# A change to a kernel

A Trainium2 kernel in raw Bass. Each change is traced through the code before it is run; then its result is given, and at the end why.

## The inputs

From the reference program:

~~~python
D_MODEL = 1024
BATCH = 1
SEQ = 256
DEPTH = 2
DEC_BATCH = 1
DEC_SEQ = 1024
PAST_LEN = 256
GRID_W = 64
EPS = 1e-6
ADA_CHUNKS = 6
DN_HEADS = 4
DN_DK = 128
DN_DV = 128
DN_CONV = 3
DN_CHUNK = 64
QK_WIDTH = DN_HEADS * DN_DK
V_WIDTH = DN_HEADS * DN_DV
POOL_WINDOWS = (2, 4, 8, 16)
POOL_GROUPS = 4
POOL_WIDTH = D_MODEL // 2
POOL_GW = POOL_WIDTH // POOL_GROUPS
OFF_Z = 2 * QK_WIDTH + V_WIDTH
OFF_AB = OFF_Z + V_WIDTH
OFF_POOL = OFF_AB + 4 * DN_HEADS
MIX0_IN = OFF_POOL + POOL_WIDTH
HY_WIDTH = D_MODEL
HY_ORDER = 2
HY_SHORT = 3
HY_EMB = 33
HY_BANDS = (HY_EMB - 1) // 2
HY_FFN = 64
HY_MAX_DECAY = math.log(1e-2) / 0.3
HY_MIN_DECAY = math.log(1e-2) / 1.5
FFN_HIDDEN = 2816
FFN_CONV = 3
kernel_name = 'hybrid_deltanet_pool_hyena_diffusion_step'
~~~

The reference program's inputs, by name, type and shape:

~~~text
x_prompt: float32 [1, 256, 1024]
x_sample: float32 [1, 1024, 1024]
state_l0_fwd: float32 [1, 4, 128, 128]
state_l0_bwd: float32 [1, 4, 128, 128]
c: float32 [1, 1024]
c_ctx: float32 [1024]
l0_ada_w: float32 [1024, 6144]
l0_ada_b: float32 [6144]
l0_norm1: float32 [1024]
l0_w_in: float32 [1024, 2576]
l0_dn_conv_w: float32 [3, 1536]
l0_dn_a_log: float32 [2, 4]
l0_dn_dt_bias: float32 [2, 4]
l0_dn_norm_w: float32 [128]
l0_pool_w: float32 [4, 128, 128]
l0_pool_scale: float32 [512]
l0_w_out: float32 [1024, 1024]
l0_norm2: float32 [1024]
l0_ffn_up: float32 [1024, 5632]
l0_ffn_conv_w: float32 [3, 3, 2816]
l0_ffn_conv_b: float32 [2816]
l0_ffn_down: float32 [2816, 1024]
l1_ada_w: float32 [1024, 6144]
l1_ada_b: float32 [6144]
l1_norm1: float32 [1024]
l1_w_in: float32 [1024, 3072]
l1_hy_short_w: float32 [3, 3072]
l1_hy_short_b: float32 [3072]
l1_hy_w1: float32 [33, 64]
l1_hy_b1: float32 [64]
l1_hy_w2: float32 [64, 64]
l1_hy_b2: float32 [64]
l1_hy_w3: float32 [64, 64]
l1_hy_b3: float32 [64]
l1_hy_w4: float32 [64, 4096]
l1_hy_freq: float32 [64]
l1_hy_bias: float32 [2, 1024]
l1_w_out: float32 [1024, 1024]
l1_norm2: float32 [1024]
l1_ffn_up: float32 [1024, 5632]
l1_ffn_conv_w: float32 [3, 3, 2816]
l1_ffn_conv_b: float32 [2816]
l1_ffn_down: float32 [2816, 1024]
final_norm: float32 [1024]
~~~

## The kernel

This version passes the check below. Parts that the changes do not touch are left out, as marked.

~~~python
import math
from contextlib import ExitStack
import concourse.bass as bass
import numpy as np
from concourse import mybir
F32 = mybir.dt.float32
F32R = mybir.dt.float32r
ALU = mybir.AluOpType
ACT = mybir.ActivationFunctionType
P = 128
D = 1024
KD = D // P
NS, NP_ = 1024, 256
N = NS + NP_
# ... lines 15 to 18 left out
HEADS = 4
# ... lines 20 to 46 left out
def constants():
    i = np.arange(P)
    r, c = i[:, None], i[None, :]
    sq = np.zeros((P, 8, P))
# ... lines 51 to 63 left out
    inv = np.zeros((4, N))
    for g, w in enumerate(WINDOWS):
        for a, n, _ in GROUPS:
# ... lines 67 to 81 left out
    lo, hi = math.log(1e-2) / 1.5, math.log(1e-2) / 0.3
# ... lines 83 to 116 left out
class Steps:
    def __init__(self, sem, names, rounds=1, before=0):
        self.sem, self.names, self.rounds, self.before = sem, list(names), rounds, before
# ... lines 120 to 122 left out
    def at(self, step, round_=0):
        return self.before + round_ * len(self.names) + self.index[step] + 1
    def end(self):
        return self.before + self.rounds * len(self.names)
    def did(self, step, round_=0):
        self.made += 1
        assert self.before + self.made == self.at(step, round_), (self.names, step, round_, self.made)
        return self.sem, 1
def build(nc, A, OUT):
    with ExitStack() as ctx:
        def sem(name):
            return ctx.enter_context(nc.semaphore(name))
        pieces = []
        PS = ctx.enter_context(nc.psum_tensor("PS", [P, 8, 512], F32))
        PSF = PS[:, :, :].rearrange("p b n -> p (b n)")
        class Region:
            def __init__(self, a, b):
                self.a, self.b = a, b
            def take(self, *shape, dtype=F32):
                n = math.prod(shape)
                self.a = -(-self.a // 8) * 8
                assert self.a + n <= self.b, (self.a, n, self.b)
                pieces.append(nc.alloc_sbuf_tensor_at(f"piece{len(pieces)}", [P, n], dtype, offset=BASE + 4 * self.a))
                v = pieces[-1][:, :]
                self.a += n
                if len(shape) == 2:
                    v = v.rearrange("p (a b) -> p a b", b=shape[1])
                if len(shape) == 3:
                    v = v.rearrange("p (a b c) -> p a b c", b=shape[1], c=shape[2])
                return v
            def half(self, *shape):
                v = self.take(*shape, dtype=F32R)
                return v, v.bitcast(F32)
        XT_AT, HT_AT, FIX_AT, W_AT = 0, KD * N, 3 * KD * N, 3 * KD * N + 1400
        XT = Region(XT_AT, HT_AT).take(KD, N)
        hr = Region(HT_AT, FIX_AT)
        (HH, HH32), (HL, HL32) = hr.half(KD, N), hr.half(KD, N)
# ... lines 160 to 162 left out
        ones = fix.take(P)
        MOD = fix.take(2, 48, 2)
        SCALE_A = fix.take(5, KD, 2)
        eps = fix.take(1)
# ... lines 167 to 169 left out
        def vec(name, i=0, n=1):
            return VC[:, VCOL[name] + i:VCOL[name] + i + n]
        def psum(bank, n):
            return PSF[:, bank * 512:bank * 512 + n]
# ... lines 174 to 179 left out
        def steps(name, names, rounds=1):
            handle, before = used.get(name) or (sem(name), 0)
            s = Steps(handle, names, rounds, before)
            used[name] = handle, s.end()
            everything.append(s)
            return s
# ... lines 186 to 190 left out
            def at(self, k):
                return self.sem, self.before + 16 * k
        def ended(eng, *which):
            for s in which:
                eng.wait_ge(s.sem, s.end())
# ... lines 196 to 239 left out
        def _(ve):
            ve.memset(VR, 0.0).then_inc(*ve0.did("zero_rows"))
            ve.memset(eps, EPS).then_inc(*ve0.did("eps"))
# ... lines 243 to 245 left out
            ve.wait_ge(ac0.sem, ac0.at("hi"))
            ve.tensor_tensor(CH[:, :, 2:4], CS, CH32[:, :, 0:2], ALU.subtract).then_inc(*ve00.did("lo"))
        @program("ac")
        def _(ac):
# ... lines 250 to 256 left out
            ac.activation(CH[:, :, 0:2], CS, ACT.Copy).then_inc(*ac0.did("hi"))
        def load_x(r, slots, pairs):
# ... lines 259 to 267 left out
                    eng.wait_ge(pe.sem, pe.at("hi", t - slots))
# ... lines 269 to 279 left out
            def low_channels(eng, t):
                eng.wait_ge(pe.sem, pe.at("lo", t))
                eng.tensor_copy(XT[:, 0:4, t * P:(t + 1) * P], PS[:, bank(t), :].rearrange("p (k t) -> p k t", t=P)).then_inc(*ve.did("lo", t))
            def high_channels(eng, t):
                eng.wait_ge(pe.sem, pe.at("hi", t))
                eng.activation(XT[:, 4:8, t * P:(t + 1) * P], PS[:, bank(t) + 1, :].rearrange("p (k t) -> p k t", t=P), ACT.Copy).then_inc(*ac.did("hi", t))
# ... lines 286 to 315 left out
        def _(ac):
            for n in range(NA):
# ... lines 318 to 320 left out
                ac.activation(AHI[n % 2][0], AW[n % RAWS], ACT.Copy).then_inc(*acA.did("hi", n))
# ... lines 322 to 324 left out
        def _(pe):
            pe.wait_ge(ve00.sem, ve00.at("lo"))
            for n in range(NA + 1):
                if n < NT:
                    x_turn(pe, n)
                if n < NA:
# ... lines 331 to 333 left out
                    for k in range(KD):
                        for w_n, w in enumerate((AHI, ALO)):
                            m = pe.matmul(PS[0:4, 2 + n % 2, :], CH[:, k, :], w[n % 2][0][:, k, :], start=k == 0 and w_n == 0, stop=k == KD - 1 and w_n == 1)
                    m.then_inc(*peA.did("rows", n))
                if n:
                    pe.wait_ge(veR.sem, veR.at("rows", n - 1))
                    for j in range(4):
                        c = (4 * (n - 1) + j) * 4
                        m = pe.transpose(PS[:, 4, c:c + 4], AR[(n - 1) % 2][0:4, j * P:(j + 1) * P], ident[0:4, 0:4])
                    m.then_inc(*peT0.did("turn", n - 1))
        @program("ve")
        def _(ve):
            for n in range(NA + 1):
                if n < NA:
                    ve.wait_ge(acA.sem, acA.at("hi", n))
# ... lines 349 to 351 left out
                if n:
# ... lines 353 to 355 left out
                    ve.tensor_copy(AR[(n - 1) % 2][0:4, :], PS[0:4, 2 + (n - 1) % 2, :]).then_inc(*veR.did("rows", n - 1))
                if 1 <= n <= NT:
                    x_low(ve, n - 1)
            ve.wait_ge(peT0.sem, peT0.end())
            ve.wait_ge(ac0.sem, ac0.at("cols1"))
            for layer in range(2):
                two = PS[:, 4, 192 * layer:192 * layer + 192].rearrange("p (m h j) -> p m h j", h=2, j=2)
                ve.tensor_tensor(MOD[:, layer], two[:, :, 0, :], bcast(vec(f"l{layer}_ada_b", 0, 48), 2), ALU.add).then_inc(*veM.did(f"hi{layer}"))
            ve.wait_ge(veM.sem, veM.at("hi1"))
            for layer in range(2):
                two = PS[:, 4, 192 * layer:192 * layer + 192].rearrange("p (m h j) -> p m h j", h=2, j=2)
# ... lines 367 to 374 left out
            for i in range(4):
                layer, second = divmod(i, 2)
                ve.tensor_tensor(SCALE_A[:, i], SCALE_A[:, i], bcast(vec(f"l{layer}_norm{second + 1}", 0, 8), 2),
                                 ALU.mult).then_inc(*veM.did(f"scale{i}"))
            ve.tensor_copy(SCALE_A[:, 4], bcast(vec("final_norm", 0, 8), 2)).then_inc(*veM.did("scale4"))
        prev = [pe0, ve0, ve00, ac0, peA, peT0, acA, veL, veR, veM] + x_steps
        LO_ON_VE = (2, 5, 7)
        def norm(prev, which, shift, early):
            r = Region(W_AT, W_AT + 7 * N)
            SQ = [r.take(N) for _ in range(2)]
            T = [r.take(N) for _ in range(4)]
            RS = r.take(N)
            ac = steps("ac_norm", ["sq"], KD)
            ac2 = steps("ac_norm_r", ["root"])
            ac3 = steps("ac_norm_m", sum([[f"s{k}", f"p{k}"] + ([] if k in LO_ON_VE else [f"hi{k}"]) for k in range(KD)], []))
            pe = steps("pe_norm", ["sum"], KD)
            ve = steps("ve_norm_r", ["inv"])
# ... lines 392 to 401 left out
            def _(eng):
                ended(eng, *prev)
                for k in range(KD):
                    eng.wait_ge(ac.sem, ac.at("sq", k))
                    for b, (a, n) in enumerate(CHUNKS):
                        m = eng.matmul(PS[:, b, 0:n], ones, SQ[k % 2][:, a:a + n], start=k == 0, stop=k == KD - 1)
                    m.then_inc(*pe.did("sum", k))
            @program("ac")
            def _(eng):
                ended(eng, *prev)
                for k in range(KD):
                    if k >= 2:
                        eng.wait_ge(pe.sem, pe.at("sum", k - 2))
                    eng.activation(SQ[k % 2], XT[:, k, :], ACT.Square).then_inc(*ac.did("sq", k))
                eng.wait_ge(pe.sem, pe.end())
                eng.activation(RS, psum(0, N), ACT.Sqrt, scale=1.0 / D, bias=eps).then_inc(*ac2.did("root"))
                early["ac"](eng)
                for k in range(KD):
                    eng.wait_ge(ve2.sem, ve2.at(f"p{k}"))
                    for (a, n, j), g in zip(GROUPS, "sp"):
                        dst = (HH[:, k] if k in LO_ON_VE else T[k % 4])[:, a:a + n]
                        eng.activation(dst, T[k % 4][:, a:a + n], ACT.Identity, bias=shift(k, j)).then_inc(*ac3.did(f"{g}{k}"))
                    if k not in LO_ON_VE:
                        eng.wait_ge(ac3.sem, ac3.at(f"p{k}"))
                        eng.activation(HH[:, k, :], T[k % 4], ACT.Copy).then_inc(*ac3.did(f"hi{k}"))
            @program("ve")
            def _(eng):
                eng.wait_ge(ac2.sem, ac2.at("root"))
                eng.reciprocal(RS, RS).then_inc(*ve.did("inv"))
                eng.wait_ge(ve.sem, ve.at("inv"))
# ... lines 432 to 450 left out
        def weight_ring(region, count):
# ... lines 452 to 454 left out
            class Ring:
# ... lines 456 to 462 left out
                        eng.wait_ge(self.ac.sem, self.ac.at("hi", i - 2))
# ... lines 464 to 466 left out
                def hi(self, eng, i, n=1024):
# ... lines 468 to 472 left out
                    eng.activation(HI[i % 2][0][:, 0:n], RAW[i % 2][:, 0:n], ACT.Copy).then_inc(*self.ac.did("hi", i))
# ... lines 474 to 476 left out
                    eng.wait_ge(self.ac.sem, self.ac.at("hi", i))
# ... lines 478 to 484 left out
        def product(eng, bank, weights, halves_of, first, last):
            wh, wl = weights
            xh, xl = halves_of
            for n_, (w, x) in enumerate(((wh, xh), (wh, xl), (wl, xh))):
                for b, (a, n) in enumerate(CHUNKS):
                    m = eng.matmul(PS[:, bank + b, 0:n], w, x[:, a:a + n], start=first and n_ == 0, stop=last and n_ == 2)
# ... lines 491 to 493 left out
        def mixer_even(before_norm, prev, h_ready, early):
            x_r = Region(XT_AT, HT_AT)
            PO, KT = x_r.take(HEADS, N), x_r.take(HEADS, N)
            r = Region(W_AT, ARENA)
            QT, VT = r.take(HEADS, N), r.take(HEADS, N)
            late = Region(r.a, r.a + 8712)
            ring_at = Region(r.a, r.a + 6144)
            r.a += 6144
            PADN = N + 4
            PAD, CV = r.take(PADN), r.take(PADN)
            POW, ABW = r.take(4, P), r.take(KD, 16)
            ABS, GG, BT, TA = r.take(NT, 16), r.take(NT, 8), r.take(NT, 8), r.take(NT, 8)
            DTB, ALOG = r.take(8), r.take(8)
            ABH, ABL = r.half(KD, 16), r.half(KD, 16)
            SQM, LVM = late.take(6, P), late.take(2, LEVELS, P)
            OT = Region(XT_AT, HT_AT).take(HEADS, N)
            top = Region(W_AT, W_AT + 2 * HEADS * N)
# ... lines 511 to 519 stand in the diff
            tiles = [("pool", g, POOL_AT + g * P) for g in range(4)]
            for kind, at in (("k", 512), ("q", 0), ("v", 1024), ("z", 1536)):
                tiles += [(kind, g, at + g * P) for g in range(HEADS)]
            n_t = len(tiles)
# ... lines 524 to 529 stand in the diff
            acB, poB = steps("ac_abw", ["hi"]), steps("po_abw", ["lo"])
            peAB = steps("pe_ab", ["ab"])
            ac = steps("ac_in0", ["s", "p"], n_t)
            acS = steps("ac_silu0", ["s", "p"], 12)
            veZ = steps("ve_zero0", ["pad", "upad"])
            ve_names, doubled = [], {}
            for g, w in enumerate(WINDOWS):
                doubled[g] = int(math.log2(w))
                ve_names += [f"pool{g}.d{i}" for i in range(doubled[g])] + [f"pool{g}.m{j}" for j in "sp"] + [f"pool{g}.u{j}" for j in "sp"]
# ... lines 539 to 541 left out
            def _(eng):
                ended(eng, *before_norm)
                for i, (kind, g, at) in enumerate(tiles):
                    ring.load(eng, i, w_in[:, :, at:at + P], (KD, P))
                    if i == 1:
                        ended(eng, *prev)
                        eng.dma_start(POW, A["l0_pool_w"].rearrange("g i o -> i g o")).then_inc(s_small, 16)
# ... lines 549 to 553 left out
                            eng.wait_ge(ve.sem, ve.at(f"pool{i - 2}.mp"))
                        eng.dma_start(INV, A["k_inv"][i - 1, :].partition_broadcast(P)).then_inc(s_inv, 16)
                for g in range(HEADS):
                    eng.wait_ge(ac.sem, ac.at("p", n_t - HEADS + g))
                    eng.dma_start(z_dram[g], (PAD, CV)[g % 2][:, 0:N]).then_inc(s_z[g % 2], 16)
            @program("pe")
            def _(eng):
                for i in range(n_t):
# ... lines 562 to 567 stand in the diff
                            h_ready(eng, k)
# ... lines 569 to 574 stand in the diff
                            m = eng.matmul(PS[:, 6, c * 16:(c + 1) * 16], x[:, k, c * P:(c + 1) * P], w[0][:, k, :],
                                           start=k == 0 and n_ == 0, stop=k == KD - 1 and n_ == 2)
                m.then_inc(*peAB.did("ab"))
# ... lines 578 to 583 stand in the diff
            def _(eng):
# ... lines 585 to 590 stand in the diff
                    if kind == "z":
                        if g < 2:
                            eng.wait_ge(acS.sem, acS.end())
                        else:
                            eng.wait_ge(s_z[g % 2], 16)
                    if kind == "pool" and g:
                        eng.wait_ge(ve.sem, ve.at(f"pool{g - 1}.up"))
                    if 5 <= i < 16:
                        eng.wait_ge(ve.sem, ve.at(f"conv{i - 5}.2"))
                    for a, n, j in GROUPS:
                        src = PSF[:, 1536 * (i % 2) + a:1536 * (i % 2) + a + n]
                        if kind == "pool":
                            at = GAP + a + GAP * j
                            m = eng.activation(UPAD[:, at:at + n], src, ACT.Copy)
                        elif kind == "z":
                            m = eng.activation((PAD, CV)[g % 2][:, a:a + n], src, ACT.Silu)
                        else:
                            at = 1 + a + 2 * j
                            m = eng.activation(PAD[:, at:at + n], src, ACT.Copy)
                        m.then_inc(*ac.did("sp"[j], i))
# ... lines 611 to 616 stand in the diff
            @program("po")
            def _(eng):
                ended(eng, *prev)
                for i in range(n_t):
                    if i >= 2:
                        ring.lo(eng, i)
                    if i == 4:
                        eng.wait_ge(acB.sem, acB.end())
                        eng.tensor_tensor(ABL[0], ABW, ABH[1], ALU.subtract).then_inc(*poB.did("lo"))
            @program("ve")
            def _(eng):
                ended(eng, *prev)
                eng.memset(PAD, 0.0).then_inc(*veZ.did("pad"))
                eng.memset(UPAD, 0.0).then_inc(*veZ.did("upad"))
                for g, w in enumerate(WINDOWS):
# ... lines 632 to 644 left out
                    for a, n, j in GROUPS:
                        at = GAP + a + GAP * j
                        eng.tensor_tensor(PO[:, g, a:a + n], src[:, at - w // 2:at - w // 2 + n], INV[:, a:a + n], ALU.mult)\
                            .then_inc(*ve.did(f"pool{g}.m{'sp'[j]}"))
                    eng.wait_ge(ve.sem, ve.at(f"pool{g}.mp"))
                    for a, n, j in GROUPS:
                        at = GAP + a + GAP * j
                        eng.tensor_tensor(PO[:, g, a:a + n], PO[:, g, a:a + n], UPAD[:, at:at + n], ALU.subtract)\
                            .then_inc(*ve.did(f"pool{g}.u{'sp'[j]}"))
                for i in range(12):
                    kind, g, _ = tiles[4 + i]
                    eng.wait_ge(ac.sem, ac.at("p", 4 + i))
                    if i:
                        eng.wait_ge(acS.sem, acS.at("p", i - 1))
                    for k in range(3):
                        wcol = vec("l0_dn_conv_w", 12 * k + pos[kind] + g)
                        src, dst = PAD[:, k:k + PADN - 2], CV[:, 1:PADN - 1]
                        if k:
                            eng.wait_ge(ve.sem, ve.at(f"conv{i}.{k - 1}"))
                            m = eng.scalar_tensor_tensor(dst, src, wcol, dst, ALU.mult, ALU.add)
# ... lines 665 to 723 stand in the diff
                eng.tensor_copy(ABS.rearrange("p t c -> p (t c)"), PS[:, 6, 0:160]).then_inc(*veG.did("copy"))
                eng.wait_ge(veG.sem, veG.at("copy"))
# ... lines 726 to 737 stand in the diff
                eng.scalar_tensor_tensor(GG, GG, -1.0, over(ALOG, NT), ALU.mult, ALU.mult).then_inc(*veG.did("ga"))
                eng.tensor_scalar(BT, BT, 1.0, None, ALU.add).then_inc(*veG.did("one"))
                eng.wait_ge(veG.sem, veG.at("one"))
                eng.reciprocal(BT, BT).then_inc(*veG.did("beta"))
            @program("po")
            def _(eng):
# ... lines 744 to 750 stand in the diff
            B = [{nm: buf(nm) for nm in ("L", "M0", "M1", "X", "Y", "R", "QK", "QD", "KD", "VB", "VN", "S")} for _ in range(2)]
            C = [{nm: late.take(4) for nm in ("gc", "gl", "eg", "egl", "cd", "nb")} for _ in range(2)]
            IT = NT
            LV = range(1, LEVELS)
            pn = ["gb", "gc", "kk", "qk", "kt", "vt", "xt"]
            for v in LV:
                pn += [f"r{v}"] + ([f"q{v}"] if v < LEVELS - 1 else []) + [f"u{v}"]
            pn += ["ks", "vn", "o", "ds"]
# ... lines 759 to 767 left out
            def chunk(it, d):
                first, count = (0, NS // P) if it < NS // P else (NS // P, NP_ // P)
# ... lines 770 to 773 left out
            def bank(d, b):
                return PS[:, 4 * d + b, :].rearrange("p (h t) -> p h t", t=P)
# ... lines 776 to 778 left out
            def _(eng):
                ended(eng, *part2)
# ... lines 781 to 786 left out
                for d, name in enumerate(("new_f", "new_b")):
                    eng.wait_ge(ve_d[d].sem, ve_d[d].end())
# ... lines 789 to 791 left out
            def _(eng):
                ended(eng, *part2)
                eng.wait_ge(s_mask, 32)
                def heads(d, b, f):
                    for hd in range(HEADS):
                        m = f(bank(d, b)[:, hd, :], hd)
                    return m
                for it in range(IT):
                    for d in DIRS:
# ... lines 801 to 804 left out
                        eng.matmul(PS[:, 4 * d, :], ones, bf["R"].rearrange("p h t -> p (h t)"), start=True, stop=True).then_inc(*pe.did("gb", it))
                        eng.matmul(PS[:, 4 * d + 3, 0:4], SQM[:, d, :], GG[:, chunk(it, d), 4 * d:4 * d + 4], start=True, stop=True).then_inc(*pe.did("gc", it))
                        cs = cols(it, d)
                        heads(d, 1, lambda o, hd: eng.matmul(o, KT[:, hd, cs], KT[:, hd, cs], start=True, stop=True)).then_inc(*pe.did("kk", it))
                        heads(d, 2, lambda o, hd: eng.matmul(o, KT[:, hd, cs], QT[:, hd, cs], start=True, stop=True)).then_inc(*pe.did("qk", it))
                    for d in DIRS:
# ... lines 811 to 813 left out
                        heads(d, 3, lambda o, hd: eng.transpose(o, KT[:, hd, cs], ident)).then_inc(*pe.did("kt", it))
                        eng.wait_ge(ve.sem, ve.at("gl", it))
                        eng.wait_ge(ac.sem, ac.at("eq", it))
                        heads(d, 0, lambda o, hd: eng.transpose(o, VT[:, hd, cs], ident)).then_inc(*pe.did("vt", it))
# ... lines 818 to 837 left out
                    for d in DIRS:
# ... lines 839 to 844 left out
                        heads(d, 3, lambda o, hd: eng.matmul(o, KT[:, hd, cs], bf["S"][:, hd, :], start=True, stop=True)).then_inc(*pe.did("ks", it))
# ... lines 846 to 859 left out
            def _(eng):
                ended(eng, *part2)
# ... lines 862 to 864 left out
                for it in range(IT):
                    for d in DIRS:
                        ve, bf, cc, c = ve_d[d], B[d], C[d], chunk(it, d)
                        tt(d, it, "gu", bf["R"], over(SQM[:, d, :], HEADS), bcast(GG[:, c, 4 * d:4 * d + 4], P), ALU.mult)
                    for d in DIRS:
                        pe, ve, bf, cc, c = pe_d[d], ve_d[d], B[d], C[d], chunk(it, d)
                        eng.wait_ge(pe.sem, pe.at("gc", it))
                        eng.tensor_copy(cc["gc"], PS[:, 4 * d + 3, 0:4]).then_inc(*ve.did("gc", it))
# ... lines 873 to 875 left out
                        tt(d, it, "tb", bf["QK"], bf["L"], over(SQM[:, 3 + 2 * d, :], HEADS), ALU.add)
                        tt(d, it, "tc", bf["L"], bf["L"], over(SQM[:, 2 + 2 * d, :], HEADS), ALU.add)
                        tt(d, it, "gl", cc["gl"], bank(d, 0)[:, :, LAST[d]], cc["gc"], ALU.subtract)
                    for d in DIRS:
# ... lines 880 to 892 left out
                        tt(d, it, "x", bf["X"], over(ident, HEADS), bf["M0"], ALU.subtract)
# ... lines 894 to 911 left out
                    for d in DIRS:
# ... lines 913 to 923 left out
                        if it == NS // P - 1:
# ... lines 925 to 934 left out
            def _(eng):
                ended(eng, *part2)
                eng.wait_ge(s_mask, 32)
                for it in range(IT):
                    for d in DIRS:
# ... lines 940 to 942 left out
                        eng.activation(bf["L"], bf["L"], ACT.Exp, scale=-1.0).then_inc(*ac.did("ea", it))
# ... lines 944 to 947 left out
                    for d in DIRS:
                        pe, ac, bf = pe_d[d], ac_d[d], B[d]
                        eng.wait_ge(pe.sem, pe.at("xt", it))
                        eng.activation(bf["Y"], bank(d, 3), ACT.Copy).then_inc(*ac.did("y", it))
                    for v in LV:
                        for d in DIRS:
                            pe, ac, bf = pe_d[d], ac_d[d], B[d]
                            eng.wait_ge(pe.sem, pe.at(f"r{v}", it))
                            eng.activation(bf["R"], bank(d, 0), ACT.Copy).then_inc(*ac.did(f"r{v}", it))
                    for d in DIRS:
                        pe, ac, bf = pe_d[d], ac_d[d], B[d]
                        eng.wait_ge(pe.sem, pe.at("vn", it))
                        eng.activation(bf["VN"], bank(d, 0), ACT.Copy).then_inc(*ac.did("vn", it))
            @program("po")
            def _(eng):
                eng.wait_ge(s_mask, 32)
                for it in range(IT):
                    for d in DIRS:
# ... lines 966 to 969 left out
                        eng.tensor_tensor(bf["M0"], bf["L"], over(LVM[:, d, 0, :], HEADS), ALU.mult).then_inc(*po.did("lm0", it))
                    for d in DIRS:
                        ac, po, bf = ac_d[d], po_d[d], B[d]
                        eng.wait_ge(ac.sem, ac.at("eq", it))
                        eng.tensor_tensor(bf["QD"], bf["QD"], QT[:, :, cols(it, d)], ALU.mult).then_inc(*po.did("qd", it))
                    for v in LV:
                        for d in DIRS:
# ... lines 977 to 981 left out
                            eng.tensor_tensor(bf[f"M{v % 2}"], bf["L"], over(LVM[:, d, v, :], HEADS), ALU.mult).then_inc(*po.did(f"lm{v}", it))
# ... lines 983 to 998 left out
            def _(eng):
                for i in range(HEADS):
                    eng.wait_ge(acH.sem, acH.at("sq", i))
                    if i == 0:
                        ended(eng, *part3)
                    if i >= 2:
                        eng.wait_ge(acH.sem, acH.at("root", i - 2))
# ... lines 1006 to 1009 left out
            def _(eng):
                ended(eng, *part3)
                eng.wait_ge(s_new, 32)
                for i in range(HEADS):
                    if i >= 2:
                        eng.wait_ge(peH.sem, peH.at("t", i - 2))
                    eng.activation(SQ2[i % 2], OT[:, i, :], ACT.Square).then_inc(*acH.did("sq", i))
                    eng.wait_ge(peH.sem, peH.at("t", i))
                    if i >= 2:
                        eng.wait_ge(veH.sem, veH.at("mul", i - 2))
                    eng.activation(RB2[i % 2], psum(3 * (i % 2), N), ACT.Sqrt, bias=eps, scale=1.0 / P).then_inc(*acH.did("root", i))
                for i in range(HEADS):
                    eng.wait_ge(veH.sem, veH.at("gate", i))
                    eng.activation(HH[:, i, :], OT[:, i, :], ACT.Copy).then_inc(*acHi.did("hi", i))
            @program("ve")
            def _(eng):
                ended(eng, *part3)
                eng.wait_ge(s_zb, 16)
                for i in range(HEADS):
                    eng.wait_ge(acH.sem, acH.at("root", i))
                    eng.reciprocal(RB2[i % 2], RB2[i % 2]).then_inc(*veH.did("inv", i))
                    eng.wait_ge(veH.sem, veH.at("inv", i))
                    eng.tensor_tensor(OT[:, i, :], OT[:, i, :], RB2[i % 2], ALU.mult).then_inc(*veH.did("mul", i))
                    eng.wait_ge(veH.sem, veH.at("mul", i))
                    eng.scalar_tensor_tensor(OT[:, i, :], OT[:, i, :], vec("l0_dn_norm_w"), ZT[:, i, :], ALU.mult, ALU.mult).then_inc(*veH.did("gate", i))
# ... lines 1035 to 1037 left out
                    eng.wait_ge(acHi.sem, acHi.at("hi", i))
# ... lines 1039 to 1048 left out
        def project(weight, region, w_free, prev, layer, x_back=None):
            ring = weight_ring(region, KD)
# ... lines 1051 to 1058 left out
            def _(eng):
                ended(eng, *prev)
                for i in range(KD):
# ... lines 1062 to 1067 left out
                    m.then_inc(*ring.pe.did("used", i))
# ... lines 1069 to 1078 left out
            def _(eng):
# ... lines 1080 to 1082 left out
                for i in range(KD):
                    eng.wait_ge(ring.pe.sem, ring.pe.at("used", i))
# ... lines 1085 to 1091 left out
        def conv_glu(layer, before_norm, prev, h_ready, early):
# ... lines 1093 to 1105 left out
            ring = weight_ring(r, len(items))
# ... lines 1107 to 1168 left out
            def _(eng):
                ended(eng, *prev)
                eng.wait_ge(veZ.sem, veZ.end())
                for i, (kind, j, m) in enumerate(items):
                    if kind == "a":
# ... lines 1174 to 1177 left out
                        eng.activation(inner, psum(0, NS).rearrange("p (r c) -> p r c", c=GRID_W), ACT.Copy).then_inc(*ac.did("grid", j))
                        eng.activation(PAD[:, GRID + 1:GRID + 1 + NP_], PSF[:, NS:N], ACT.Copy).then_inc(*ac.did("line", j))
# ... lines 1180 to 1182 left out
                    elif kind == "g":
                        ring.hi(eng, i + 2, size(i + 2))
                        eng.wait_ge(ve.sem, ve.at("hid", j))
                        eng.activation(HIDS[j % SLOTS][0][0], CV[j % 2], ACT.Copy).then_inc(*ac.did("hi", j))
# ... lines 1187 to 1194 left out
                        eng.wait_ge(ac.sem, ac.at("hi", j))
# ... lines 1196 to 1198 left out
            def _(eng):
                ended(eng, *prev)
                eng.memset(PAD, 0.0).then_inc(*veZ.did("pad"))
                for i, (kind, j, mp) in enumerate(items):
                    if kind == "a":
# ... lines 1204 to 1208 left out
                        for k in range(9):
                            w = vec(w_name, k * KH + j)
                            src = grid[:, k // 3:k // 3 + ROWS, k % 3:k % 3 + GRID_W]
                            if k == 0:
                                eng.tensor_scalar(acc, src, w, vec(b_name, j), ALU.mult, ALU.add).then_inc(*ve.did("grid0", j))
# ... lines 1214 to 1216 left out
                        for k in range(3):
                            w = vec(w_name, (3 + k) * KH + j)
                            src, dst = PAD[:, GRID + k:GRID + k + NP_], CV[j % 2][:, NS:N]
                            if k == 0:
                                eng.tensor_scalar(dst, src, w, vec(b_name, j), ALU.mult, ALU.add).then_inc(*ve.did("line0", j))
# ... lines 1222 to 1224 left out
                    elif kind == "g":
                        eng.wait_ge(ac.sem, ac.at("gelu", j))
                        eng.wait_ge(pe.sem, pe.at("used", i))
                        eng.tensor_tensor(CV[j % 2], CV[j % 2], psum(3, N), ALU.mult).then_inc(*ve.did("hid", j))
# ... lines 1229 to 1314 left out
        def mixer_hyena(before_norm, prev, h_ready, early):
# ... lines 1316 to 1331 left out
            ring = weight_ring(r, n_t)
# ... lines 1333 to 1386 left out
            def _(eng):
# ... lines 1388 to 1398 left out
                for n, (kind, f) in slots():
# ... lines 1400 to 1410 left out
                    if n % 4 == 1 and 5 <= n < 18:
                        c = (n - 5) // 4
                        if c:
                            eng.wait_ge(peF["p"].sem, peF["p"].at("tap1", 2 * c - 1))
                            eng.wait_ge(veF["p"].sem, veF["p"].at("bias", 2 * c - 1))
                            eng.wait_ge(acF["p"].sem, acF["p"].at("win1", 2 * c - 1))
                        else:
                            eng.wait_ge(acM.sem, acM.end())
                            eng.wait_ge(peM.sem, peM.end())
# ... lines 1420 to 1424 left out
            def _(eng):
                for n, (kind, f) in slots():
                    if n < n_t:
# ... lines 1428 to 1435 left out
                        m.then_inc(*ring.pe.did("used", n))
# ... lines 1437 to 1456 left out
                    if kind == "tap":
                        c, order = JOBS[f]
                        eng.wait_ge(s_c, 48 * (c + 1))
                        eng.wait_ge(acM.sem, acM.end())
# ... lines 1461 to 1486 left out
            def _(eng):
                ended(eng, *prev)
                eng.wait_ge(veZ.sem, veZ.end())
                for n, (kind, f) in slots():
                    if n < n_t:
                        eng.wait_ge(ring.pe.sem, ring.pe.at("used", n))
                        if n:
                            eng.wait_ge(veW.sem, veW.at("c2", n - 1))
                        for a, w, j in GROUPS:
                            at = 1 + a + 2 * j
                            eng.activation(PAD[:, at:at + w], PSF[:, a:a + w], ACT.Copy).then_inc(*acW.did("sp"[j], n))
                        ring.hi(eng, n + 2)
                    if n:
# ... lines 1500 to 1502 left out
                        eng.activation(STG, psum(3, N).rearrange("p (t c) -> p t c", c=P), ACT.Copy).then_inc(*acT.did("e", n - 1))
# ... lines 1504 to 1507 left out
                    if kind == "tap":
                        eng.wait_ge(s_c, 48 * (JOBS[f][0] + 1))
                        eng.wait_ge(s_k, 64)
                        eng.wait_ge(peM.sem, peM.end())
# ... lines 1512 to 1518 left out
                    if kind == "leaf":
                        for g in "sp":
                            for l in LEAVES[g]:
                                eng.wait_ge(peF[g].sem, peF[g].at(f"h{l}", f))
                                eng.activation(row(KB[g], 2 * l, 2), PS[:, small_bank(acF[g], f"h{l}", f), :], ACT.Copy).then_inc(*acF[g].did(f"h{l}", f))
                            eng.wait_ge(peF[g].sem, peF[g].at("hx", f))
                            eng.activation(KB[g][:, 2 * len(LEAVES[g]), :], PS[:, small_bank(acF[g], "hx", f), 0:HC], ACT.Copy).then_inc(*acF[g].did("hx", f))
# ... lines 1526 to 1531 left out
            def _(eng):
# ... lines 1533 to 1535 left out
                for n, (kind, f) in slots():
# ... lines 1537 to 1550 left out
                    if kind == "mlp":
                        bias = vec(f"l1_hy_b{f + 1}")[0:FFN64, :]
# ... lines 1553 to 1564 left out
                            eng.scalar_tensor_tensor(ARG[half], TMP[half], -TWO_PI_HI, ARG[half], ALU.mult, ALU.add).then_inc(*ve.did("hi", i))
                            eng.wait_ge(ve.sem, ve.at("hi", i))
# ... lines 1567 to 1571 left out
                    if kind == "tap":
                        order = JOBS[f][1]
                        for g in "sp":
                            ve, K, T, tn = veF[g], KB[g], TB[g], T_OF[g]
                            for b in range(tn):
                                eng.wait_ge(peF[g].sem, peF[g].at(f"tap{b}", f))
                                eng.wait_ge(acF[g].sem, acF[g].at(f"win{b}", f))
                                eng.tensor_tensor(row(K, 2 * b, 2), row(K, 2 * b, 2), PS[:, small_bank(ve, f"k{b}", f), :], ALU.mult).then_inc(*ve.did(f"k{b}", f))
                            eng.wait_ge(ve.sem, ve.at(f"k{tn - 1}", f))
                            eng.tensor_tensor(K[0:1, 0, :], K[0:1, 0, :], BIAS[0:1, order, :], ALU.add).then_inc(*ve.did("bias", f))
                            eng.wait_ge(ve.sem, ve.at("bias", f))
# ... lines 1583 to 1589 left out
            part1 = [ring.pe, ring.ac, ring.po, peT, acW, acT, veW, peM, veM_, acM] + [x[g] for x in (peF, acF, veF) for g in "sp"]
# ... lines 1591 to 1625 left out
            def _(eng):
# ... lines 1627 to 1653 left out
                for g in "sp":
                    eng.wait_ge(veC[g].sem, veC[g].end())
# ... lines 1656 to 1692 left out
            def _(eng):
                ended(eng, *part1)
                for rnd, (c, order) in enumerate(JOBS):
                    for g in "ps":
                        for l in LEAVES[g]:
                            eng.wait_ge(peC[g].sem, peC[g].at(f"i{l}", rnd))
                            eng.activation(row(TB2[g], 2 * l, 2), PS[:, bank_of(g, "i", l), :], ACT.Copy).then_inc(*acC[g].did(f"i{l}", rnd))
                    if order:
                        for half in range(2):
                            eng.wait_ge(peO.sem, peO.at(f"t{half}", c))
                            eng.activation(HH[:, 2 * c + half, :], psum(3 * half, N), ACT.Copy).then_inc(*acO.did(f"hi{half}", c))
# ... lines 1704 to 1707 left out
                            eng.activation(TURNED, psum(3 * half, N), ACT.Copy).then_inc(*acO.did(f"all{half}", c))
# ... lines 1709 to 1722 left out
            def _(eng):
# ... lines 1724 to 1736 left out
                def gate(g, last, scale):
# ... lines 1738 to 1741 left out
                    eng.scalar_tensor_tensor(row(dst, f, n), row(TB2[g], 0, n), scale, row(X, f, n), ALU.mult, ALU.mult).then_inc(*veC[g].did("gate", rnd))
# ... lines 1743 to 1758 left out
        before, early = prev, {}
# ... lines 1760 to 1762 left out
        before, early = prev, {}
# ... lines 1764 to 1766 left out
        def store(prev, final):
            r = Region(W_AT, ARENA)
            OR = [r.take(D) for _ in range(3)]
            SQ = [r.take(N) for _ in range(2)]
# ... lines 1771 to 1780 left out
            def _(eng):
                ended(eng, *prev)
                if final:
                    for k in range(KD):
                        eng.wait_ge(acn.sem, acn.at("sq", k))
# ... lines 1786 to 1788 left out
                    eng.wait_ge(ven.sem, ven.end())
# ... lines 1790 to 1797 left out
            def _(eng):
                if final:
                    eng.wait_ge(acr.sem, acr.at("root"))
                    eng.reciprocal(RS, RS).then_inc(*ven.did("inv"))
                    eng.wait_ge(ven.sem, ven.at("inv"))
                    for k in range(KD):
                        eng.scalar_tensor_tensor(XT[:, k, :], XT[:, k, :], vec("final_norm", k), RS, ALU.mult, ALU.mult).then_inc(*ven.did(f"m{k}"))
                for t in range(NT):
# ... lines 1806 to 1808 left out
                    eng.tensor_copy(OR[t % 3][:, 0:512], PS[:, (2 * t) % 8, :]).then_inc(*ve.did("lo", t))
            @program("ac")
            def _(eng):
                if final:
                    ended(eng, *prev)
                    for k in range(KD):
                        if k >= 2:
                            eng.wait_ge(pen.sem, pen.at("sum", k - 2))
                        eng.activation(SQ[k % 2], XT[:, k, :], ACT.Square).then_inc(*acn.did("sq", k))
# ... lines 1818 to 1820 left out
                    eng.wait_ge(pe.sem, pe.at("hi", t))
# ... lines 1822 to 1828 left out
                    eng.wait_ge(ac.sem, ac.at("hi", t))
# ... lines 1830 to 1870 left out
~~~

## The check

Each version is built for the chip and then run in the instruction-level simulator with its race detector on. The run must end, and the outputs must be finite and agree with the reference within bounds. A version can fail by a data race, a semaphore race, a deadlock, NaN or inf, wrong values, a read of memory that it has not written, or a refusal by the build. The simulator fills memory that was never written with NaN and refuses most reads of bytes that still belong to an earlier tile.

## Change 1, to the kernel above

~~~diff
--- before.py
+++ after.py
@@ -511,9 +511,7 @@
             GAP = 8
             WU = GAP + NS + GAP + NP_ + GAP
             UPAD, PA, PB, INV = top.take(WU), top.take(WU), top.take(WU), top.take(N)
-            h = Region(HT_AT, HT_AT + HEADS * N)
-            SQ = [h.take(N) for _ in range(2)]
-            RB = [h.take(N) for _ in range(2)]
+            SQ, RB = VT[:, 2, :], VT[:, 3, :]
             z_dram = nc.dram_tensor("z_gate", (HEADS, P, N), F32, kind="Internal").ap()
             s_z = [sem(f"z_stored{i}") for i in range(2)]
             w_in = A["l0_w_in"].rearrange("(k p) n -> p k n", p=P)
@@ -524,6 +522,10 @@
             dest = {"q": QT, "k": KT, "v": VT}
             pos = {"q": 0, "k": 4, "v": 8}
             ring = weight_ring(ring_at, n_t)
+            norm_tiles = [(KT, g, 1.0) for g in range(4)] + [(QT, g, float(P) ** -0.5) for g in range(4)]
+            N_L2, SUM_P, SUM_S = len(norm_tiles), 5 * 512 + NP_, 6 * 512
+            peN, veN = steps("pe_l2", ["t"], N_L2), steps("ve_l2", ["inv", "mul"], N_L2)
+            acN, acR = steps("ac_l2", ["sq"], N_L2), steps("ac_l2r", ["s", "p"], N_L2)
             s_small, s_mask, s_inv = sem("mix0_small_landed"), sem("masks_landed"), sem("inv_landed")
             early.update(ac=lambda eng: [ring.hi(eng, i) for i in range(2)], po=lambda eng: [ring.lo(eng, i) for i in range(2)])
             pe = ring.pe
@@ -562,6 +564,15 @@
                     ring.ready(eng, i)
                     if i >= 2:
                         eng.wait_ge(ac.sem, ac.at("p", i - 2))
+                    n = i - 7
+                    if 0 <= n < N_L2:
+                        eng.wait_ge(acN.sem, acN.at("sq", n))
+                        if n:
+                            eng.wait_ge(acR.sem, acR.at("p", n - 1))
+                        eng.matmul(PSF[:, SUM_P:SUM_P + NP_], ones, SQ[:, NS:N], start=True, stop=True)
+                        for a in (0, 512):
+                            m = eng.matmul(PSF[:, SUM_S + a:SUM_S + a + 512], ones, SQ[:, a:a + 512], start=True, stop=True)
+                        m.then_inc(*peN.did("t", n))
                     wh, wl = ring.get(i, (KD, P))
                     for k in range(KD):
                         if i == 0:
@@ -569,6 +580,7 @@
                         m = product(eng, 3 * (i % 2), (wh[:, k, :], wl[:, k, :]), (HH[:, k], HL[:, k]), k == 0, k == KD - 1)
                     m.then_inc(*pe.did("used", i))
                 eng.wait_ge(poB.sem, poB.end())
+                eng.wait_ge(acR.sem, acR.end())
                 for c in range(NT):
                     for k in range(KD):
                         for n_, (x, w) in enumerate(((HH, ABH), (HL, ABH), (HH, ABL))):
@@ -578,6 +590,10 @@
             def silu(eng, i):
                 kind, g, _ = tiles[4 + i]
                 eng.wait_ge(ve.sem, ve.at(f"conv{i}.2"))
+                if i == 10:
+                    eng.wait_ge(peN.sem, peN.end())
+                if i == 11:
+                    eng.wait_ge(veN.sem, veN.end())
                 for a, n, j in GROUPS:
                     eng.activation(dest[kind][:, g, a:a + n], CV[:, 1 + a + 2 * j:1 + a + 2 * j + n], ACT.Silu).then_inc(*acS.did("sp"[j], i))
             @program("ac")
@@ -585,6 +601,12 @@
                 ended(eng, *prev)
                 eng.wait_ge(veZ.sem, veZ.end())
                 for i, (kind, g, _) in enumerate(tiles):
+                    if 0 <= i - 7 < N_L2:
+                        eng.wait_ge(peN.sem, peN.at("t", i - 7))
+                        if i > 7:
+                            eng.wait_ge(veN.sem, veN.at("mul", i - 8))
+                        eng.activation(RB[:, 0:NS], PSF[:, SUM_S:SUM_S + NS], ACT.Sqrt, bias=eps).then_inc(*acR.did("s", i - 7))
+                        eng.activation(RB[:, NS:N], PSF[:, SUM_P:SUM_P + NP_], ACT.Sqrt, bias=eps).then_inc(*acR.did("p", i - 7))
                     if i == 16:
                         silu(eng, 11)
                     eng.wait_ge(pe.sem, pe.at("used", i))
@@ -611,6 +633,12 @@
                     ring.hi(eng, i + 2)
                     if 5 <= i < 16:
                         silu(eng, i - 5)
+                    if 0 <= i - 5 < N_L2:
+                        t, gg, _ = norm_tiles[i - 5]
+                        eng.wait_ge(acS.sem, acS.at("p", i - 5))
+                        if i > 5:
+                            eng.wait_ge(peN.sem, peN.at("t", i - 6))
+                        eng.activation(SQ, t[:, gg, :], ACT.Square).then_inc(*acN.did("sq", i - 5))
                     if i == 2:
                         eng.wait_ge(s_small, 64)
                         eng.activation(ABH[0], ABW, ACT.Copy).then_inc(*acB.did("hi"))
@@ -665,59 +693,44 @@
                         else:
                             m = eng.tensor_scalar(dst, src, wcol, None, ALU.mult)
                         m.then_inc(*ve.did(f"conv{i}.{k}"))
-            part1 = [pe, peAB, ac, acS, ve, ring.ac, ring.po, acB, poB]
-            peN = steps("pe_l2", ["t"], 12)
-            acN = steps("ac_l2", ["sq"], 8)
-            acR = steps("ac_l2r", ["root"], 8)
+                    if 0 <= i - 3 < N_L2:
+                        t, gg, scale = norm_tiles[i - 3]
+                        eng.wait_ge(acR.sem, acR.at("p", i - 3))
+                        eng.reciprocal(RB, RB).then_inc(*veN.did("inv", i - 3))
+                        eng.wait_ge(veN.sem, veN.at("inv", i - 3))
+                        eng.scalar_tensor_tensor(t[:, gg, :], RB, scale, t[:, gg, :], ALU.mult, ALU.mult).then_inc(*veN.did("mul", i - 3))
+            part1 = [pe, peAB, ac, acS, ve, ring.ac, ring.po, acB, poB, peN, veN, acN, acR]
+            peP = steps("pe_pool", ["t"], 4)
             acP = steps("ac_pool", ["p", "hi"], 4)
             poP = steps("po_pool", ["lo"], 4)
             acG = steps("ac_gate", ["exp_a", "ln", "sig", "a"])
-            veN = steps("ve_l2", ["inv", "mul"], 8)
             veG = steps("ve_gate", ["copy", "dt", "abs", "g", "ga", "one", "beta"])
-            norm_tiles = [(KT, g, 1.0) for g in range(4)] + [(QT, g, float(P) ** -0.5) for g in range(4)]
             a_cols = ABS.rearrange("p t (a b c) -> p t a b c", a=2, b=2)
             def pair(ap):
                 return ap.rearrange("p t (a c) -> p t a c", a=2)
             @program("pe")
             def _(eng):
-                for i in range(12):
-                    if i < 8:
-                        eng.wait_ge(acN.sem, acN.at("sq", i))
-                        if i == 0:
-                            ended(eng, *part1)
-                        if i >= 2:
-                            eng.wait_ge(acR.sem, acR.at("root", i - 2))
-                    else:
-                        eng.wait_ge(*((acR.sem, acR.at("root", i - 2)) if i < 10 else (acP.sem, acP.at("p", i - 10))))
+                ended(eng, *part1)
+                for i in range(4):
+                    if i >= 2:
+                        eng.wait_ge(acP.sem, acP.at("p", i - 2))
                     for b, (a, n) in enumerate(CHUNKS):
-                        lhs, rhs = (ones, SQ[i % 2]) if i < 8 else (POW[:, i - 8, :], PO[:, i - 8, :])
-                        m = eng.matmul(PS[:, 3 * (i % 2) + b, 0:n], lhs, rhs[:, a:a + n], start=True, stop=True)
-                    m.then_inc(*peN.did("t", i))
+                        m = eng.matmul(PS[:, 3 * (i % 2) + b, 0:n], POW[:, i, :], PO[:, i, a:a + n], start=True, stop=True)
+                    m.then_inc(*peP.did("t", i))
             @program("ac")
             def _(eng):
                 ended(eng, *part1)
-                for i in range(9):
-                    if i < 8:
-                        t, g, _ = norm_tiles[i]
-                        if i >= 2:
-                            eng.wait_ge(peN.sem, peN.at("t", i - 2))
-                        eng.activation(SQ[i % 2], t[:, g, :], ACT.Square).then_inc(*acN.did("sq", i))
-                    if i:
-                        eng.wait_ge(peN.sem, peN.at("t", i - 1))
-                        if i >= 3:
-                            eng.wait_ge(veN.sem, veN.at("mul", i - 3))
-                        eng.activation(RB[(i - 1) % 2], psum(3 * ((i - 1) % 2), N), ACT.Sqrt, bias=eps).then_inc(*acR.did("root", i - 1))
-                for g in range(4):
-                    eng.wait_ge(peN.sem, peN.at("t", 8 + g))
-                    eng.activation(PO[:, g, :], psum(3 * (g % 2), N), ACT.Identity, bias=0.0, scale=vec("l0_pool_scale", g)).then_inc(*acP.did("p", g))
-                    eng.wait_ge(acP.sem, acP.at("p", g))
-                    eng.activation(HH[:, 4 + g, :], PO[:, g, :], ACT.Copy).then_inc(*acP.did("hi", g))
                 eng.wait_ge(veG.sem, veG.at("abs"))
                 eng.activation(TA, TA, ACT.Exp, scale=-1.0).then_inc(*acG.did("exp_a"))
                 eng.wait_ge(acG.sem, acG.at("exp_a"))
                 eng.activation(TA, TA, ACT.Ln, bias=1.0).then_inc(*acG.did("ln"))
                 eng.activation(pair(BT), a_cols[:, :, :, 1, :], ACT.Exp, scale=-1.0).then_inc(*acG.did("sig"))
                 eng.activation(ALOG, ALOG, ACT.Exp).then_inc(*acG.did("a"))
+                for g in range(4):
+                    eng.wait_ge(peP.sem, peP.at("t", g))
+                    eng.activation(PO[:, g, :], psum(3 * (g % 2), N), ACT.Identity, bias=0.0, scale=vec("l0_pool_scale", g)).then_inc(*acP.did("p", g))
+                    eng.wait_ge(acP.sem, acP.at("p", g))
+                    eng.activation(HH[:, 4 + g, :], PO[:, g, :], ACT.Copy).then_inc(*acP.did("hi", g))
             @program("ve")
             def _(eng):
                 eng.wait_ge(peAB.sem, peAB.end())
@@ -726,12 +739,6 @@
                 eng.tensor_tensor(pair(GG), a_cols[:, :, :, 0, :], pair(over(DTB, NT)), ALU.add).then_inc(*veG.did("dt"))
                 eng.wait_ge(veG.sem, veG.at("dt"))
                 eng.scalar_tensor_tensor(TA, GG, -1.0, GG, ALU.mult, ALU.max).then_inc(*veG.did("abs"))
-                for i in range(8):
-                    t, g, scale = norm_tiles[i]
-                    eng.wait_ge(acR.sem, acR.at("root", i))
-                    eng.reciprocal(RB[i % 2], RB[i % 2]).then_inc(*veN.did("inv", i))
-                    eng.wait_ge(veN.sem, veN.at("inv", i))
-                    eng.scalar_tensor_tensor(t[:, g, :], RB[i % 2], scale, t[:, g, :], ALU.mult, ALU.mult).then_inc(*veN.did("mul", i))
                 eng.wait_ge(acG.sem, acG.at("a"))
                 eng.scalar_tensor_tensor(GG, GG, 0.0, TA, ALU.max, ALU.add).then_inc(*veG.did("g"))
                 eng.wait_ge(veG.sem, veG.at("g"))
@@ -744,7 +751,7 @@
                 for g in range(4):
                     eng.wait_ge(acP.sem, acP.at("hi", g))
                     eng.tensor_tensor(HL[:, 4 + g, :], PO[:, g, :], HH32[:, 4 + g, :], ALU.subtract).then_inc(*poP.did("lo", g))
-            part2 = [peN, acN, acR, acP, acG, veN, veG, poP]
+            part2 = [peP, acP, acG, veG, poP]
             places = [Region(HT_AT, HT_AT + HEADS * N), Region(HT_AT + KD * N, HT_AT + KD * N + HEADS * N), late]
             def buf(name):
                 return next(reg for reg in places if reg.a + 512 <= reg.b).take(HEADS, P)
~~~

### Trace

1. The hunks, in order.
- H1: `SQ, RB` become single buffers `VT[:, 2, :]`, `VT[:, 3, :]`, no longer in the HT region.
- H2: new steps `peN`, `veN`, `acN`, `acR` with 8 rounds; `SUM_P` = 2816, `SUM_S` = 3072 in `PSF`.
- H3: PE at trips i = 7..14 issues three ones-matmuls of `SQ` into `SUM_P` and `SUM_S`.
- H4: PE waits `acR.end()` before the AB matmuls into bank 6.
- H5: `silu` 10 waits `peN.end()`, `silu` 11 waits `veN.end()`.
- H6: ScalarE at i = 7..14 takes two Sqrt from PSUM into `RB`.
- H7: ScalarE at i = 5..12 squares `t[:, gg, :]` into `SQ`.
- H8: VectorE at its i = 3..10 does reciprocal and scale; part 2 keeps only pool matmuls (`peP`); the gate activations move before the pool ones.
- H9: the VectorE norm loop leaves part 2.
- H10: `part2` shrinks.

2. PSUM geometry. Tiles: 0..3 pool, 4..7 k, 8..11 q, 12..15 v, 16..19 z. `SUM_S` covers 3072..4095, banks 6 and 7. `SUM_P` is bank 5, columns 256..511. Product i writes banks `3 * (i % 2) + b`; ScalarE reads `PSF[:, 1536 * (i % 2) + a: ...]` over N = 1280, so odd tiles occupy 1536..2815, and bank 5 columns 0..255 hold their last chunk. The bytes are disjoint from `SUM_P`, but the bank is shared. Each matmul output fits one bank (256 or 512 columns).

3. Written-bits in bank 5. The Trainium skill, PSUM — Partial Sum Buffer, states that a first matmul clears the bits of the whole bank, not the data. Does the `SUM_P` matmul cut an open group? It is issued before the `for k` loop of product i and after `pe.did("used", i-1)`, so no group is open. Product i odd then starts in bank 5 and clears bits over `SUM_P`, whose data stays and is only read. Values hold.

4. Bank 5 in time. The same page states that two engines on one bank and quadrant collide even on disjoint columns, so the guard goes by bank. Two pairs need testing.
- Pair (a): PE writes `SUM_P` at trip i; ScalarE copies tile i-1 out of bank 5 when i-1 is odd. At i = 8 (n = 1) PE waits `acN.at("sq", 1)`, made at ScalarE trip 6, and `acR.at("p", 0)`, made at the head of ScalarE trip 7. After that root ScalarE waits `pe.at("used", 7)` and copies tile 7, `ac.did("p", 7)` reading `PSF[2560:2816]` for a = 1024. PE at i = 8 waited only `ac.at("p", 6)`. So PE, having finished product 7, issues the `SUM_P` matmul into bank 5 while ScalarE, released by the same "used 7", reads tile 7 from banks 3..5. No printed wait orders them.
- Pair (b): ScalarE trip 7 reads `SUM_P` in bank 5 after `peN.at("t", 0)`. PE, right after `peN.did("t", 0)`, starts product 7 into banks 3, 4, 5 with no wait on `acR.at("p", 0)`; that wait comes only at i = 8. Product 7 runs 72 matmuls, a third of them into bank 5, while the Sqrt of `SUM_P` follows the 1024-column Sqrt. `ring.ready` is left out; it gates weights for tile 7, and `ring.hi(eng, 7)` is issued at ScalarE trip 5, before these roots. The same holds at i = 9, 11, 13.
Both pairs are unordered accesses of TensorE and ScalarE to bank 5 on all 128 partitions; pair (b) at i = 7 comes first. The open doubt is whether the detector tracks banks or bytes; the Trainium skill does not say, but the check lists a bank conflict as a race.

5. Banks 6 and 7. PE trip n+7 waits `acR.at("p", n-1)` (n ≥ 1), which on the in-order ScalarE follows "s". The AB group waits `acR.end()`. Earlier users of banks 6 and 7 (`load_x`) lie behind `prev`. Ordered.

6. `SQ`. Written at ScalarE trip n+5 after `peN.at("t", n-1)`, read by PE trip n+7 after `acN.at("sq", n)`. Can the wait cycle? ScalarE trip 6 waits t0, issued at PE trip 7. PE trip 7 waits `ac.at("p", 5)` and sq0, both from ScalarE trip 5, and `ring.ready(7)`, hi 7 from trip 5. PE trip 8 waits `ac p 6`, hi 8 and sq1 from trip 6, and root 0 from the head of trip 7, which waits only t0. Last: sq7 at trip 12 waits t6 (PE trip 13), which needs `ac p 11`, sq6, root 5 (head of trip 12). All precede. No cycle.

7. `RB` and VectorE. Root n at ScalarE trip n+7 waits `veN mul n-1`, made at VectorE trip n+2. That trip waits `ac p n+6`, `acS p n+1` (silu n+1 at ScalarE trip n+6) and `acR p n-1` (trip n+6). All come before trip n+7. For n = 1: root 1 at trip 8 waits mul 0 at VectorE trip 3, which needs ac p 7, silu 2 (trip 7)? The printed wait is `acS.at("p", i-1)` = 2, made in trip 7 after `conv2.2`. Trip 7 also waits `conv2.2` from VectorE trip 2, which needs ac p 6. Silu 3 at trip 8 waits `conv3.2`, issued before inv 0 in VectorE trip 3. Consistent. The scale of `t[:, gg]` follows root n, which follows t n, sq n and silu n, so the in-place write comes after the square's read.

8. Aliasing with `VT`. `silu` i writes `dest[kind][:, g]` for tile 4+i: i = 10 is v head 2 (`SQ`), i = 11 is v head 3 (`RB`). Silu 10 at trip 15 waits `peN.end()`; silu 11 at trip 16 waits `veN.end()`, made at VectorE trip 10. VectorE trip 11 waits `acS p 10`; silu 11 waits `conv11.2`. No cycle, and both aliases are free when overwritten. `VT` overlaps `top` (QT and VT span 8N): `UPAD, PA, PB, INV` take 3 × 1304 + 1280 = 5192 words, past QT's 5120 by 72, into VT head 0 only, below head 2 at 7680.

9. Counts. `did` order: `acR` s, p per round; `veN` inv, mul; `peN` one each, rounds 0..7. Names `pe_l2`, `ac_l2`, `ac_l2r`, `ve_l2` are reused, `pe_pool` is one new semaphore. Assertions hold.

10. Part 2. PE and ScalarE begin with `ended(eng, *part1)`. ScalarE waits `veG abs`, which depends on `peAB` alone; pool activations wait `peP t g`, PE i = 2 waits `acP p 0`. VectorE reads bank 6 while PE writes banks 0..5. The removed loops took only waits on `acN`, `acR`, `veN`, now in `part1`. Clean.

11. Weighing. No deadlock, no stale read, values unchanged. The one fault is bank 5: ScalarE reads `SUM_P` while product 7 writes columns 0..255, and the `SUM_P` matmul at even i meets the copy of the odd tile. The missing order holds on every schedule. Forecast: a data race as a PSUM bank conflict, with a pass possible only if the detector goes by bytes.

Verdict before the run: it fails with a data race (chance of passing: 30 in 100).

### Result

The version failed with a data race.

~~~text
PsumBankConflict: PSUM bank conflict (core 0): Activation READ(PS) and the earlier PE WRITE(PS) both use PSUM bank 5, partitions 0-31, and nothing orders them: the earlier instruction is PE instruction #1124 and engine Activation is only synchronized with PE instructions through #1097.
Prior Instruction I-2582 :  PE Matmult out=[dt.float32@PS_set+2560:[[4096, 128], [1, 256]]] in=[dt.float32r@piece1_50_set+3584:[[10240, 128], [1, 256]], dt.float32r@piece64_113_set+256:[[1024, 128], [1, 128]]] start_tensor_calc=False stop_tensor_calc=False tile_size=(128, 128) tile_position=(0, 0) 
Current Instruction I-27779 : ACT Activation out=[dt.float32@piece39_88_set+4864:[[5120, 128], [1, 256]]] in=[dt.float32@PS_set+2816:[[4096, 128], [1, 256]], dt.float32@piece8_57_set:[[1, 128], [1, 1]], 1, 0] func=ActivationFunctionType.Sqrt  update:S[ac_l2r]++1
~~~

## Trying a fix

Step 4, pair (b), found this fault. PE instruction #1124 is a product matmul writing bank 5 at column 2560; the Activation `Sqrt`, counted in `ac_l2r`, reads `SUM_P` at 2816 in the same bank. A repair that keeps `SUM_P` in bank 5 must order both pairs, including product 15 against the last root.

~~~diff
--- before.py
+++ after.py
@@ -570,8 +570,12 @@
                         if n:
                             eng.wait_ge(acR.sem, acR.at("p", n - 1))
+                        if i % 2 == 0:
+                            eng.wait_ge(ac.sem, ac.at("p", i - 1))
                         eng.matmul(PSF[:, SUM_P:SUM_P + NP_], ones, SQ[:, NS:N], start=True, stop=True)
                         for a in (0, 512):
                             m = eng.matmul(PSF[:, SUM_S + a:SUM_S + a + 512], ones, SQ[:, a:a + 512], start=True, stop=True)
                         m.then_inc(*peN.did("t", n))
+                    if i % 2 and 0 <= n <= N_L2:
+                        eng.wait_ge(acR.sem, acR.at("p", min(n, N_L2 - 1)))
                     wh, wl = ring.get(i, (KD, P))
                     for k in range(KD):
~~~

Odd products 7 to 15 now start after the root that last read bank 5, and each even-trip `SUM_P` matmul starts after the copy of the odd tile. The new risk is a wait cycle. Root n needs only `t` n and `mul` n-1, and copy i-1 needs only product i-1 and earlier convolutions, so none appears. No count or space changes. A second fault in left-out lines or in part 2 remains possible. Chance of passing: 86 in 100.

The patched version passed the check.

The run confirms that both pairs of step 4 are now ordered and that the added waits close no cycle; it tested neither wait alone, and the patched version was not run on a chip. The forecast's "Root n needs only `t` n and `mul` n-1" counts direct waits: in ScalarE's order root n also follows trip n+6, and copy i-1 also follows the root at the head of its own trip. The patch cures the fault but gives up overlap: odd products wait in banks 3 and 4 too, and at trips 8, 10, 12 and 14 the `SUM_S` matmuls and the product behind them wait for the copy.

## Why change 1 failed

The deciding rule comes from the Trainium skill, PSUM — Partial Sum Buffer: two engines on one bank and quadrant collide even on disjoint columns. The message applies that rule, and by the same page a chip raises a collision error and can return wrong data. Before the change bank 5 held one result at a time, and in the product loop `ac.at("p", i - 2)` guarded its reuse.

The trace in hindsight. Step 4, pair (b), decided it. The doubt there and in step 11 is settled: the detector goes by bank and quadrant. Pair (a) was never reported, since the failing run stopped at pair (b) and the patch orders both. Pair (b)'s list of later trips ends at 13, but product 15 also had no wait on the last root, read at trip 14; the patch adds it. One clause of step 4 is false: the check as printed names a data race but does not list a bank conflict. Step 10's list of removed waits omits those on `peN`, which also stands in `part1`, so its conclusion holds. The patched version's pass agrees with steps 6, 7 and 8, which found no cycle. Steps 4 and 6 assumed what the left-out `ring.ready` waits on. Step 2 took the chunk layout without `CHUNKS` printed, and the message confirms 256 columns at 2560. Step 5 assumed that `load_x` uses banks 6 and 7, though its `bank` is left out. The step lists that step 9 counts are printed in the diff.

To carry over. When a change packs a new matmul result into spare columns of a PSUM bank that another accumulation uses, list every access of that bank by TensorE, ScalarE and VectorE, reads and writes alike. Check that waits order every two accesses by different engines that share a 32-partition quadrant, since disjoint columns do not separate them.
